# A change to a kernel

A Trainium2 kernel in Tile. Each change is traced through the code before it is run; then its result is given, and at the end why.

## The inputs

From the reference program:

~~~python
D_MODEL = 2048
BATCH = 1
SEQ = 256
DEPTH = 2
DEC_BATCH = 1
DEC_SEQ = 64
PAST_LEN = 512
CHUNK = 64
N_EVEN = (DEPTH + 1) // 2
N_ODD = DEPTH // 2
MLA_HEADS = 8
Q_RANK = 512
KV_RANK = 512
NOPE_DIM = 128
ROPE_DIM = 64
V_DIM = 128
ROPE_THETA = 10000.0
MLA_SCALE = (NOPE_DIM + ROPE_DIM) ** -0.5
MLA_QBLK = 128
MASK_NEG = -1e30
POOL_WINDOWS = (2, 4, 8, 16)
POOL_GROUPS = len(POOL_WINDOWS)
POOL_WIDTH = D_MODEL - MLA_HEADS * V_DIM
POOL_GROUP_DIM = POOL_WIDTH // POOL_GROUPS
POOL_KEEP = max(POOL_WINDOWS) - 1
IN_EVEN = Q_RANK + KV_RANK + ROPE_DIM + POOL_WIDTH
C_HEADS = 16
HEAD_F = 128
HEAD_I = D_MODEL // C_HEADS
C_FDIM = C_HEADS * HEAD_F
C_IDIM = C_HEADS * HEAD_I
IN_ODD = 2 * C_FDIM + 2 * C_IDIM
HGRN_BLK = 32
F_MIN = 1e-30
D_FF = 5632
CONV_W = 3
EPS = 1e-6
kernel_name = "mla_pool_hgrn2_convffn_stream_step"
F32 = jnp.float32
~~~

The reference program's inputs, by name, type and shape:

~~~text
x_prompt: float32 [1, 256, 2048]
x_sample: float32 [1, 64, 2048]
cache_mla_latent: float32 [1, 1, 512, 512]
cache_mla_krope: float32 [1, 1, 512, 64]
state_pool: float32 [1, 1, 15, 1024]
state_hgrn: float32 [1, 1, 16, 128, 128]
state_ffn_conv: float32 [2, 1, 2, 11264]
g_mix: float32 [2, 2048]
g_ffn: float32 [2, 2048]
g_final: float32 [2048]
w_in_a: float32 [1, 2048, 2112]
g_qa: float32 [1, 512]
w_qb: float32 [1, 512, 1536]
g_kva: float32 [1, 512]
w_uk: float32 [1, 512, 8, 128]
w_uv: float32 [1, 512, 8, 128]
w_pool: float32 [1, 4, 256, 256]
pool_scale: float32 [1, 1024]
w_out_a: float32 [1, 2048, 2048]
w_in_c: float32 [1, 2048, 8192]
lb_param: float32 [1, 2048]
g_onorm: float32 [1, 128]
w_out_c: float32 [1, 2048, 2048]
w_up: float32 [2, 2048, 11264]
conv_w: float32 [2, 3, 11264]
conv_b: float32 [2, 11264]
w_down: float32 [2, 5632, 2048]
~~~

## The kernel

This version passes the check below. Parts that the changes do not touch are left out, as marked.

~~~python
import numpy as np
import concourse.bacc as bacc
import concourse.bass as bass
import concourse.tile as tile
from concourse import mybir
from concourse.bass_utils import run_bass_kernel_spmd
F32 = mybir.dt.float32
F32R = mybir.dt.float32r
U8 = mybir.dt.uint8
AF = mybir.ActivationFunctionType
ALU = mybir.AluOpType
AX = mybir.AxisListType
P = 128
D = 2048
KD = D // P
LP, LS = 256, 64
T = LP + LS
PAST = 512
NKEY = T + PAST
DFF = 5632
MFF = DFF // P
QF = 11
NQ = MFF // QF
HEADS = 8
RD = 64
SCALE = (128 + RD) ** -0.5
CHEADS = 16
EPS = 1e-6
F_MIN = 1e-30
MASKED = -1e30
WINDOWS = (2, 4, 8, 16)
KEEP = 15
SUB = 8
CH = 8
RAW = 4
AHEAD = 3
NTILES = 6160
V_MIX, V_FFN, V_FIN, V_QA, V_KVA, V_PS, V_LB, V_ON, V_CNT, NV = 0, 32, 64, 80, 84, 88, 96, 112, 113, 129
LEVELS = (2, 4, 8, 16, 32, 64)
STACKED = (8, 9)
class Trunk:
    def __init__(self, nc, tc, io):
        self.nc, self.tc, self.io = nc, tc, io
        self.order = []
        self.uid = 0
        self.pending = []
        self.bgs = []
        self.next_hi = self.next_lo = 0
    def name(self, s="t"):
        self.uid += 1
        return f"{s}{self.uid}"
    def psum(self):
        return self.ps.tile([P, 512], F32, tag="ps", name=self.name("ps"))
    def quad(self, dt=F32):
        return self.qp.tile([P, 4, T], dt, tag="q", name=self.name("q"))
    def tmp(self, tag, shape, dt=F32, bufs=2, pool=None):
        return (pool or self.tp).tile(shape, dt, tag=tag, bufs=bufs, name=self.name(tag))
    def load_chunk(self, c):
        if c * CH >= NTILES:
            return
        t = self.wp.tile([P, CH, P], F32, tag="raw", bufs=RAW, name=self.name("raw"))
        self.nc.sync.dma_start(t, self.io["w"][c].rearrange("p (t m) -> p t m", t=CH))
        self.raw[c] = t
    def warm(self, func):
        t = self.cp.tile([P, 1], F32, tag="warm", bufs=1, name=self.name("warm"))
        self.nc.scalar.activation(t, self.eps, func)
    def split_hi(self, s):
        per = CH // SUB
        c, o = s // per, (s % per) * SUB
        hi = self.wp.tile([P, SUB, P], F32R, tag="whi", bufs=AHEAD + 1, name=self.name("whi"))
        self.nc.scalar.copy(hi, self.raw[c][:, o:o + SUB])
        self.whl[s] = [hi, None]
    def split_lo(self, s):
        per = CH // SUB
        c, o = s // per, (s % per) * SUB
        lo = self.wp.tile([P, SUB, P], F32R, tag="wlo", bufs=AHEAD + 1, name=self.name("wlo"))
        self.nc.vector.tensor_tensor(lo, self.raw[c][:, o:o + SUB], self.whl[s][0].bitcast(F32), op=ALU.subtract)
        self.whl[s][1] = lo
        if s in STACKED:
            self.nc.scalar.copy(self.whl[s][0][:, :, RD:], lo[:, :, RD:])
        if o + SUB == CH:
            del self.raw[c]
            self.load_chunk(c + RAW)
    def split_ahead(self, hi, lo):
        last = NTILES // SUB - 1
        while self.next_hi <= min(hi, last):
            self.split_hi(self.next_hi)
            self.next_hi += 1
        while self.next_lo <= min(lo, last):
            self.split_lo(self.next_lo)
            self.next_lo += 1
    def next_w(self, key, k, m):
        n = len(self.order)
        self.order.append((key, k, m))
        s, i = divmod(n, SUB)
        if i == 0:
            self.whl.pop(s - 1, None)
            self.split_ahead(s + AHEAD, s + AHEAD - 1)
        if i == 5:
            self.split_ahead(-1, s + AHEAD)
        hi, lo = self.whl[s]
        self.wpos = hi, lo, i
        return hi[:, i], lo[:, i]
    def next_w2(self, key, k, m):
        self.next_w(key, k, m)
        self.next_w(key, k, m + 1)
        hi, lo, i = self.wpos
        assert i % 2 == 1
        return tuple(t[:, i - 1:i + 1].rearrange("p a m -> p (a m)") for t in (hi, lo))
    def later(self, tiles, fn):
        self.pending.append([tiles, fn])
    def flush(self):
        while self.pending:
            todo, self.pending = self.pending, []
            for _, fn in todo:
                fn()
    def tick(self):
        for e in self.pending:
            e[0] -= 1
        due = [e for e in self.pending if e[0] <= 0]
        if due:
            self.pending = [e for e in self.pending if e[0] > 0]
            for e in due:
                e[1]()
        for e in list(self.bgs):
            e[1] -= 1
            if e[1] <= 0:
                self.step_bg(e)
    def add_bg(self, gen, delay):
        self.bgs.append([gen, delay])
    def step_bg(self, e):
        try:
            e[1] = next(e[0])
        except StopIteration:
            self.bgs.remove(e)
    def drain_bg(self):
        while self.bgs:
            self.step_bg(self.bgs[0])
    def mm(self, acc, key, k, m, xs, first, last):
        wh, wl = self.next_w(key, k, m)
        xh, xl = xs
        t = self.nc.tensor
        t.matmul(acc, wh, xh, start=first, stop=False)
        t.matmul(acc, wh, xl, start=False, stop=False)
        t.matmul(acc, wl, xh, start=False, stop=last)
        self.tick()
    def gemm(self, key, ms, ks, xs, evac, first=1, rest=1, tail=0, on_k=None, before=None):
        groups = [ms[:first]]
        i = first
        while i < len(ms):
            groups.append(ms[i:i + rest])
            i += rest
        for gi, g in enumerate(groups):
            accs = [self.psum()[:, :T] for _ in g]
            if gi == 0 and tail:
                steps = [(j, k) for j in range(len(g)) for k in ks[:-tail]]
                steps += [(j, k) for j in range(len(g)) for k in ks[-tail:]]
            else:
                steps = [(j, k) for k in ks for j in range(len(g))]
            for j, k in steps:
                if gi == 0 and on_k is not None and j == 0:
                    on_k(k)
                self.mm(accs[j], key, k, g[j], xs(k), k == ks[0], k == ks[-1])
            if gi == 0 and before is not None:
                before()
            for j, m in enumerate(g):
                evac(m, accs[j])
    def split_scaled(self, hi, lo, src, g, wait=0):
        self.nc.scalar.activation(hi, src, AF.Copy, scale=g)
        self.soon(wait, lambda: self.nc.vector.scalar_tensor_tensor(
            lo, src, g, hi.bitcast(F32), op0=ALU.mult, op1=ALU.subtract))
    def split_plain(self, hi, lo, src, wait=0):
        self.nc.scalar.copy(hi, src)
        self.soon(wait, lambda: self.nc.vector.tensor_tensor(lo, src, hi.bitcast(F32), op=ALU.subtract))
    def soon(self, wait, fn):
        if wait:
            self.later(wait, fn)
        else:
            fn()
    def new_ssq(self):
        return self.cp.tile([P, T], F32, tag="ssq", bufs=2, name=self.name("ssq"))
    def add_sq(self, ssq, src, first, wait=0):
        nc = self.nc
        if first:
            nc.scalar.activation(ssq, src, AF.Square)
        else:
            sq = self.cp.tile([P, T], F32, tag="sq", bufs=2, name=self.name("sq"))
            nc.scalar.activation(sq, src, AF.Square)
            self.soon(wait, lambda: nc.vector.tensor_add(ssq, ssq, sq))
    def halves(self, src, tag, pool):
        hi, lo = (pool.tile([P, T], F32R, tag=t, bufs=b, name=self.name(t)) for t, b in tag)
        self.split_plain(hi, lo, src)
        return hi, lo
    def sums(self, p, mat, parts):
        for i, x in enumerate(parts):
            self.nc.tensor.matmul(p, mat, x, start=i == 0, stop=i == 1)
    def std(self, parts, n):
        p = self.psum()[:, :T]
        self.sums(p, self.ones_r, parts)
        std = self.cp.tile([P, T], F32, tag="std", bufs=1, name=self.name("std"))
        self.nc.scalar.activation(std, p, AF.Sqrt, bias=self.eps, scale=1.0 / n)
        return std
    def rstd(self, std, tag="rstd", bufs=2, pool=None):
        r = (pool or self.cp).tile([P, T], F32, tag=tag, bufs=bufs, name=self.name(tag))
        self.nc.vector.reciprocal(r, std)
        return r
    def vec(self, i):
        return self.vecs[:, i:i + 1]
    def xt(self, k):
        return self.x[k // 4][:, k % 4]
    def begin_norm(self, gbase):
        self.xh = [self.quad(F32R) for _ in range(4)]
        self.xl = [self.quad(F32R) for _ in range(4)]
        self.ssq = self.new_ssq()
        self.gbase = gbase
    def prep(self, k, wait=2):
        src = self.xt(k)
        self.split_scaled(self.xh[k // 4][:, k % 4], self.xl[k // 4][:, k % 4], src, self.vec(self.gbase + k), wait)
        self.add_sq(self.ssq, src, k == 0, wait)
    def ssq_parts(self, ssq):
        return self.halves(ssq, (("sq", 2), ("sq", 2)), self.cp)
    def end_norm(self):
        parts = self.ssq_parts(self.ssq)
        def end():
            std = self.std(parts, D)
            self.later(3, lambda: setattr(self, "r", self.rstd(std)))
        self.later(4, end)
    def spread(self, held, evac, start, step):
        for i, (m, acc) in enumerate(held):
            self.later(start + step * i, lambda m=m, acc=acc: evac(m, acc))
    def xs(self, k):
        return self.xh[k // 4][:, k % 4], self.xl[k // 4][:, k % 4]
    def add_x(self, m, acc):
        self.nc.vector.tensor_add(self.xt(m), acc, self.xt(m))
    def run(self):
        nc, tc, io = self.nc, self.tc, self.io
        with (
            tc.tile_pool(name="cp", bufs=1) as self.cp,
            tc.tile_pool(name="wp", bufs=1) as self.wp,
            tc.tile_pool(name="qp", bufs=20) as self.qp,
            tc.tile_pool(name="ps", bufs=8, space=bass.MemoryType.PSUM) as self.ps,
        ):
            cp = self.cp
            self.eps = cp.tile([P, 1], F32, name="eps")
            nc.gpsimd.memset(self.eps, EPS)
            self.warm(AF.Sqrt)
            self.vecs = cp.tile([P, NV], F32, name="vecs")
            self.x = [self.quad() for _ in range(4)]
            self.raw, self.whl = {}, {}
            nc.gpsimd.dma_start(self.vecs, io["vecs"])
            self.first = []
            for i in range(2):
                t = self.wp.tile([P, CH, P], F32, tag="raw", bufs=RAW, name=self.name("raw"))
                src = io["w"][0].rearrange("p (t m) -> p t m", t=CH)
                nc.sync.dma_start(t[:, :CH // 2], src[:, i * CH // 2:(i + 1) * CH // 2])
                self.first.append(t)
                nc.sync.dma_start(self.x[0][:, i], io["x"][0, :, i])
            for k in range(2, 4):
                nc.sync.dma_start(self.x[0][:, k], io["x"][0, :, k])
            self.load_chunk(1)
            nc.sync.dma_start(self.x[1], io["x"][1])
            self.load_chunk(2)
            self.mats = cp.tile([P, 5, P], F32, name="mats")
            self.ones, self.ident, self.perm, self.fold, self.fold_perm = (self.mats[:, i] for i in range(5))
            self.layer0()
            self.ffn(0, V_MIX + KD)
            self.layer1()
            self.ffn(1, None)
            self.final()
        assert len(self.order) == NTILES, len(self.order)
    def layer0(self):
        nc, tc, io = self.nc, self.tc, self.io
        with tc.tile_pool(name="l0", bufs=1) as self.tp:
            tp = self.tp
            self.latT = tp.tile([P, 4, NKEY], F32, name="latT")
            self.kpe = tp.tile([P, NKEY], F32, name="kpe")
            self.latn = tp.tile([P, 5, 512], F32, name="latn")
            self.rope = tp.tile([P, 2, T], F32, name="rope")
            self.misc = (
                (self.latT[:, :, T:], io["latT"]),
                (self.kpe[:, T:], io["kpe"]),
                (self.latn[LS:, 0], io["latn"][LS:, 0]), (self.latn[:, 1:], io["latn"][:, 1:]),
            )
            with tc.tile_pool(name="l0a", bufs=1) as self.sp:
                ys = self.project()
                self.flush()
            with tc.tile_pool(name="l0b", bufs=1) as self.sp:
                self.attention(ys)
    def project(self):
        nc, io = self.nc, self.io
        poolst = self.sp.tile([P, 8, KEEP], F32, name="poolst")
        poolout = self.sp.tile([P, 8, 2, KEEP], F32, name="poolout")
        def load_misc():
            for dst, src in (*self.misc, (poolst, io["poolst"])):
                nc.sync.dma_start(dst, src)
        self.later(50, load_misc)
        self.begin_norm(V_MIX)
        hi = self.wp.tile([P, SUB, P], F32R, tag="whi", bufs=AHEAD + 1, name="whi_first")
        lo = self.wp.tile([P, SUB, P], F32R, tag="wlo", bufs=AHEAD + 1, name="wlo_first")
        self.whl[0] = [hi, lo]
        self.next_hi = self.next_lo = 1
        for k in range(2):
            c = slice(k * SUB // 2, (k + 1) * SUB // 2)
            raw = self.first[k][:, :SUB // 2]
            nc.scalar.copy(hi[:, c], raw)
            self.prep(k, 0)
            nc.vector.tensor_tensor(lo[:, c], raw, hi[:, c].bitcast(F32), op=ALU.subtract)
            self.load_chunk(RAW - 1 + k)
            nc.sync.dma_start(self.x[2 + k], io["x"][2 + k])
        nc.sync.dma_start(self.mats, io["mats"])
        nc.sync.dma_start(self.rope, io["rope"])
        self.split_ahead(1, 1)
        self.prep(2, 0)
        self.mats_r = self.tp.tile([P, 3, P], F32R, name="mats_r")
        self.ones_r = self.cp.tile([P, P], F32R, name="ones_r")
        def round_mats():
            nc.scalar.copy(self.ones_r, self.ones)
            nc.scalar.copy(self.mats_r, self.mats[:, 2:])
        self.later(50, round_mats)
        self.perm_r, self.fold_r, self.fold_perm_r = (self.mats_r[:, i] for i in range(3))
        def on_k(k):
            if k + 3 < KD:
                self.prep(k + 3)
        ckv = self.quad()
        st = {}
        def evac_kv(m, acc):
            if m == 0:
                st["ssq"] = self.new_ssq()
            nc.vector.tensor_tensor(ckv[:, m], acc, self.r, op=ALU.mult)
            self.add_sq(st["ssq"], ckv[:, m], m == 0, 2)
        pre = []
        self.gemm("kv", list(range(4)), list(range(KD)), self.xs, lambda m, acc: pre.append((m, acc)), first=4,
                  on_k=on_k)
        self.later(2, self.end_norm)
        self.spread(pre, evac_kv, 12, 4)
        acc = self.psum()[:, :T]
        for k in range(KD):
            w, _ = self.next_w("rope", k, 0)
            assert len(self.order) - 1 - k == STACKED[0] * SUB
            for i, x in enumerate(self.xs(k)):
                nc.tensor.matmul(acc, w, x, start=k == i == 0, stop=k == KD - 1 and i == 1)
            self.tick()
        kr = self.tmp("kr", [P, T], bufs=1)
        nc.vector.tensor_tensor(kr, acc, self.r, op=ALU.mult)
        self.later(4, lambda: self.rotate(kr, [(self.kpe[:, :T], slice(0, P), slice(0, T))], True))
        self.later(14, lambda: nc.gpsimd.dma_start(io["o_kpe"], self.kpe[:RD, :T]))
        def lat_std():
            parts = self.ssq_parts(st["ssq"])
            self.later(4, lambda: st.update(std=self.std(parts, 512)))
        def lat_norm():
            rkv = self.rstd(st["std"], tag="rkv", bufs=1, pool=self.tp)
            for m in range(4):
                nc.vector.scalar_tensor_tensor(
                    self.latT[:, m, :T], ckv[:, m], self.vec(V_KVA + m), rkv, op0=ALU.mult, op1=ALU.mult)
            nc.gpsimd.dma_start(io["o_lat"], self.latT[:, :, :T])
            self.lath, self.latl = self.quad(F32R), self.quad(F32R)
            nc.scalar.copy(self.lath[:, :, :LP], self.latT[:, :, :LP])
            self.later(4, lambda: nc.vector.tensor_tensor(
                self.latl[:, :, :LP], self.latT[:, :, :LP], self.lath[:, :, :LP].bitcast(F32), op=ALU.subtract))
        def lat_tr():
            p = self.psum()
            for m in range(4):
                nc.tensor.transpose(p[:LS, m * P:(m + 1) * P], self.latT[:, m, LP:T], self.ident)
            nc.scalar.copy(self.latn[:LS, 0], p[:LS])
        self.later(16, lat_std)
        self.later(24, lat_norm)
        self.later(48, lat_tr)
        cq = self.quad()
        sq = {}
        def evac_q(m, acc):
            if m == 0:
                sq["ssq"] = self.new_ssq()
                sq["h"], sq["l"] = self.quad(F32R), self.quad(F32R)
            nc.vector.tensor_tensor(cq[:, m], acc, self.r, op=ALU.mult)
            self.add_sq(sq["ssq"], cq[:, m], m == 0, 2)
            self.split_scaled(sq["h"][:, m], sq["l"][:, m], cq[:, m], self.vec(V_QA + m), 2)
        self.gemm("q", list(range(4)), list(range(KD)), self.xs, evac_q)
        def q_std():
            parts = self.ssq_parts(sq["ssq"])
            self.later(4, lambda: sq.update(std=self.std(parts, 512)))
        def q_norm():
            self.rq = self.rstd(sq["std"], tag="rq", bufs=1, pool=self.tp)
        self.later(8, q_std)
        self.later(15, q_norm)
        self.qn = (sq["h"], sq["l"])
        ph = [self.quad(F32R) for _ in range(2)]
        pl = [self.quad(F32R) for _ in range(2)]
        NE = KEEP + LP + KEEP + LS
        def evac_z(m, acc):
            g = m // 2
            w = WINDOWS[g]
            z = self.tmp("z", [P, NE], pool=self.sp)
            nc.gpsimd.memset(z[:, :KEEP], 0.0)
            nc.gpsimd.tensor_copy(z[:, KEEP + LP:2 * KEEP + LP], poolst[:, m])
            nc.vector.tensor_tensor(z[:, KEEP:KEEP + LP], acc[:, :LP], self.r[:, :LP], op=ALU.mult)
            nc.vector.tensor_tensor(z[:, 2 * KEEP + LP:], acc[:, LP:], self.r[:, LP:], op=ALU.mult)
            nc.gpsimd.tensor_copy(poolout[:, m, 0], z[:, LP:LP + KEEP])
            nc.gpsimd.tensor_copy(poolout[:, m, 1], z[:, NE - KEEP:])
            s, h, lo = z, 1, 0
            while h < w:
                n = self.tmp("zs", [P, NE], pool=self.sp)
                nc.vector.tensor_add(n[:, lo + h:], s[:, lo + h:], s[:, lo:NE - h])
                s, lo, h = n, lo + h, 2 * h
            p = self.tmp("p", [P, T], bufs=1, pool=self.sp)
            for a, b, o in ((KEEP, LP, 0), (2 * KEEP + LP, LS, LP)):
                nc.vector.scalar_tensor_tensor(
                    p[:, o:o + b], s[:, a:a + b], 1.0 / w, z[:, a:a + b], op0=ALU.mult, op1=ALU.subtract)
            e = w - 1
            nc.vector.tensor_tensor(p[:, :e], s[:, KEEP:KEEP + e], self.vecs[:, V_CNT:V_CNT + e], op=ALU.mult)
            nc.vector.tensor_tensor(p[:, :e], p[:, :e], z[:, KEEP:KEEP + e], op=ALU.subtract)
            self.split_plain(ph[m // 4][:, m % 4], pl[m // 4][:, m % 4], p, 2)
            if m == 1:
                nc.gpsimd.dma_start(io["o_pool"], poolout)
        self.gemm("z", [6, 7, 4, 5, 2, 3, 0, 1], list(range(KD)), self.xs, evac_z)
        yh = [self.quad(F32R) for _ in range(2)]
        yl = [self.quad(F32R) for _ in range(2)]
        def evac_p(m, acc):
            self.split_scaled(yh[m // 4][:, m % 4], yl[m // 4][:, m % 4], acc, self.vec(V_PS + m))
        for g in reversed(range(4)):
            self.gemm(f"pool{g}", [0, 1], [0, 1],
                      lambda k, g=g: (ph[g // 2][:, (2 * g + k) % 4], pl[g // 2][:, (2 * g + k) % 4]),
                      lambda m, acc, g=g: evac_p(2 * g + m, acc))
        def ys(k):
            k -= 8
            return yh[k // 4][:, k % 4], yl[k // 4][:, k % 4]
        return ys
    def rotate(self, a, outs, fold=False):
        nc = self.nc
        parts = self.halves(a, (("rt1", 1), ("rt2", 1)), self.tp)
        def turn():
            p = self.psum()[:, :T]
            self.sums(p, self.fold_perm_r if fold else self.perm_r, parts)
            src = a
            if fold:
                src = self.psum()[:, :T]
                self.sums(src, self.fold_r, parts)
            t1 = self.tmp("rt1", [P, T], bufs=1)
            t2 = self.tmp("rt2", [P, T], bufs=1)
            nc.vector.tensor_tensor(t1, src, self.rope[:, 0], op=ALU.mult)
            nc.vector.tensor_tensor(t2, p, self.rope[:, 1], op=ALU.mult)
            for dst, rows, cols in outs:
                nc.vector.tensor_add(dst, t1[rows, cols], t2[rows, cols])
        self.later(4, turn)
    def attention(self, yp):
        nc, tc, io = self.nc, self.tc, self.io
        def pool_half(a, b, **kw):
            self.gemm("wo_a", list(range(a, b)), list(reversed(range(8, 16))), yp, self.add_x, **kw)
        pool_half(0, 6, first=2, tail=2)
        bdq = self.quad()
        bd = [bdq.rearrange("p a t -> p (a t)")[:, i * 640:(i + 1) * 640] for i in range(2)]
        nc.gpsimd.memset(bdq, 0.0)
        yh = [self.quad(F32R) for _ in range(2)]
        yl = [self.quad(F32R) for _ in range(2)]
        pt = self.sp.tile([P, 11, P], F32, name="pt")
        pts = pt[:, :5]
        ptp = pt[:, 5:].rearrange("p (h i) q -> p h (i q)", h=2)
        nc.gpsimd.memset(pt[:, 4], 0.0)
        qn = self.qn
        uks = {}
        def load_uk(j):
            uks[j] = self.tmp("ukt", [P, 2, 512], bufs=1, pool=self.sp)
            nc.sync.dma_start(uks[j], io["ukT"][2 * j:2 * j + 2].rearrange("h d r -> d h r"))
        def part_a(j):
            uk = uks.pop(j)
            qq = self.quad()
            qf = qq[:, :2]
            ql = qq[:, 2:].rearrange("p a t -> p (a t)")[:, :512].rearrange("p (r h q) -> p r h q", r=4, h=2)
            kq = self.quad().rearrange("p a t -> p (a t)")
            kn = kq[:, :512].rearrange("p (h k) -> p h k", h=2)
            b = bd[j % 2]
            def evac_n(m, acc):
                nc.vector.tensor_tensor(qf[:, m % 2], acc, self.rq, op=ALU.mult)
            def evac_r(m, acc):
                kr = self.tmp("kr", [P, T], bufs=1)
                nc.vector.tensor_tensor(kr, acc, self.rq, op=ALU.mult)
                outs = []
                for h in range(2):
                    rows = slice(h * 64, (h + 1) * 64)
                    outs.append((b[rows, h * LP:(h + 1) * LP], rows, slice(0, LP)))
                    outs.append((b[rows, 2 * LP + h * LS:2 * LP + (h + 1) * LS], rows, slice(LP, T)))
                self.later(3, lambda: self.rotate(kr, outs))
            xs = lambda k: (qn[0][:, k], qn[1][:, k])
            self.gemm("qb", [2 * j, 2 * j + 1], list(range(4)), xs, evac_n)
            self.gemm("qb", [8 + j], list(range(4)), xs, evac_r)
            for hh in range(2):
                acc = self.psum()[:, :LP]
                for r in range(4):
                    wh, wl = self.next_w(f"kn{2 * j + hh}", r, 0)
                    xh, xl = self.lath[:, r, :LP], self.latl[:, r, :LP]
                    nc.tensor.matmul(acc, wh, xh, start=r == 0, stop=False)
                    nc.tensor.matmul(acc, wh, xl, start=False, stop=False)
                    nc.tensor.matmul(acc, wl, xh, start=False, stop=r == 3)
                    self.tick()
                nc.scalar.copy(kn[:, hh], acc)
                if hh == 0:
                    p = self.psum().rearrange("p (r h q) -> p r h q", r=4, h=2)
                    for r in range(4):
                        for h in range(2):
                            nc.tensor.matmul(p[:, r, h], uk[:, h, r * P:(r + 1) * P], qf[:, h, LP:],
                                             start=True, stop=True)
                    nc.vector.tensor_copy(ql, p)
            return qf, ql, kn, kq[:, 512:].rearrange("p (h k) -> p h k", h=2)
        def part_b(j, qs):
            qf, ql, kn, pp = qs
            b = bd[j % 2]
            pq = self.quad().rearrange("p a t -> p (a t)")[:, :9 * LS]
            st = self.tmp("sm", [P, 5, 8], pool=self.sp)
            finish = lambda: None
            def norm(u, v, out):
                if u == 4:
                    nc.vector.tensor_add(v[:, 4:5], v[:, 4:5], v[:, 5:6])
                nc.vector.reciprocal(v[:, 6:7], v[:, 4:5])
                nc.vector.tensor_scalar_mul(out, out, v[:, 6:7])
            for u in (4, 0, 1, 2, 3):
                v = st[:, u]
                ps = []
                if u == 4:
                    out = pq
                    for a in (LP, LP + 288):
                        p = self.psum()[:, :288]
                        for r in range(4):
                            nc.tensor.matmul(p, ql[:, r].rearrange("p h q -> p (h q)"), self.latT[:, r, a:a + 288],
                                             start=r == 0, stop=False)
                        nc.tensor.matmul(p, b[:, 2 * LP:], self.kpe[:, a:a + 288], start=False, stop=True)
                        ps.append(p)
                else:
                    h, c = divmod(u, 2)
                    n = P * (c + 1)
                    out = pp[:, h, P * c:P * c + n]
                    p = self.psum()[:, :n]
                    nc.tensor.matmul(p, qf[:, h, c * P:(c + 1) * P], kn[:, h, :n], start=True, stop=False)
                    nc.tensor.matmul(p, b[:, h * LP + c * P:h * LP + (c + 1) * P], self.kpe[:, :n],
                                     start=False, stop=True)
                    nc.vector.memset(p[:64, n - 64:], MASKED)
                    ps.append(p)
                for i, p in enumerate(ps):
                    nc.vector.reduce_max(v[:, i:i + 1], p, axis=AX.X)
                if u == 4:
                    nc.vector.tensor_max(v[:, 0:1], v[:, 0:1], v[:, 1:2])
                nc.vector.tensor_scalar_mul(v[:, 2:3], v[:, 0:1], -SCALE)
                for i, p in enumerate(ps):
                    o = out[:, i * 288:(i + 1) * 288] if u == 4 else out
                    nc.scalar.activation(o, p, AF.Exp, bias=v[:, 2:3], scale=SCALE, accum_out=v[:, 4 + i:5 + i])
                finish()
                finish = lambda u=u, v=v, out=out: norm(u, v, out)
            finish()
            return pq, pp
        def part_d(pqs):
            pq, pp = pqs
            a, b = self.psum(), self.psum()
            for i in range(4):
                nc.tensor.transpose(a[:, i * P:(i + 1) * P], pq[:, i * P:(i + 1) * P], self.ident)
            nc.tensor.transpose(b[:LS, :P], pq[:, 4 * P:], self.ident)
            nc.vector.tensor_copy(pts[:, :4], a.rearrange("p (i q) -> p i q", q=P))
            nc.scalar.copy(pts[:LS, 4], b[:LS, :P])
            for h in range(2):
                p = self.psum()
                for i in range(3):
                    nc.tensor.transpose(p[:, i * P:(i + 1) * P], pp[:, h, i * P:(i + 1) * P], self.ident)
                (nc.vector.tensor_copy, nc.scalar.copy)[h](ptp[:, h], p[:, :3 * P])
        def part_e():
            oq = self.quad(F32R).rearrange("p a t -> p (a t)")[:, :1024].rearrange("p (s c) -> p s c", s=2)
            p = self.psum()
            for r in range(4):
                for kt in range(5):
                    nc.tensor.matmul(p[:, r * P:(r + 1) * P], self.latn[:, kt, r * P:(r + 1) * P],
                                     pts[:, kt], start=kt == 0, stop=kt == 4)
            self.split_plain(oq[:, 0], oq[:, 1], p)
            return oq.rearrange("p s (r c) -> p s r c", r=4)
        def part_f(j, oq):
            accs = [self.psum()[:, :2 * P] for _ in range(3)]
            ws = []
            def three(acc, xh, xl, w, r):
                nc.tensor.matmul(acc, xh, w[0], start=r == 0, stop=False)
                nc.tensor.matmul(acc, xl, w[0], start=False, stop=False)
                nc.tensor.matmul(acc, xh, w[1], start=False, stop=r == 3)
            for r in range(4):
                ws.append(self.next_w2("uv", r, 2 * j))
                for kt in range(2):
                    c = slice(kt * P, (kt + 1) * P)
                    three(accs[kt], self.lath[:, r, c], self.latl[:, r, c], ws[r], r)
                self.tick()
                self.tick()
            v = self.quad().rearrange("p a t -> p (a t)")
            for kt in range(2):
                nc.scalar.copy(v[:, kt * 256:(kt + 1) * 256], accs[kt])
            for r in range(4):
                three(accs[2], oq[:, 0, r], oq[:, 1, r], ws[r], r)
            ysn = v[:, 512:640]
            for hh in range(2):
                r = slice(hh * LS, (hh + 1) * LS)
                nc.vector.tensor_copy(ysn[r], accs[2][r, hh * P:(hh + 1) * P])
            return v
        def part_g(j, v):
            t = self.psum()[:, :P]
            nc.tensor.transpose(t, v[:, 512:640], self.ident)
            for hh in range(2):
                h = 2 * j + hh
                y = self.psum()[:, :LP]
                vh = [v[:, kt * 256 + hh * P:kt * 256 + (hh + 1) * P] for kt in range(2)]
                nc.tensor.matmul(y, vh[0], ptp[:, hh, :LP], start=True, stop=False)
                nc.tensor.matmul(y[:, P:], vh[1], ptp[:, hh, LP:], start=False, stop=True)
                hi, lo = yh[h // 4][:, h % 4], yl[h // 4][:, h % 4]
                self.split_plain(hi[:, LP:], lo[:, LP:], t[:, hh * LS:(hh + 1) * LS])
                self.split_plain(hi[:, :LP], lo[:, :LP], y)
        load_uk(0)
        ql = part_a(0)
        load_uk(1)
        pool_half(6, 10)
        pq = part_b(0, ql)
        pool_half(10, 12)
        for j in range(4):
            if j < 3:
                ql = part_a(j + 1)
                if j < 2:
                    load_uk(j + 2)
            else:
                pool_half(14, 15)
            if j:
                part_g(j - 1, v)
            part_d(pq)
            if j == 0:
                pool_half(12, 14)
            if j < 3:
                pq = part_b(j + 1, ql)
            else:
                pool_half(15, KD)
            oq = part_e()
            v = part_f(j, oq)
        ys = lambda k: (yh[k // 4][:, k % 4], yl[k // 4][:, k % 4])
        accs = [self.psum()[:, :T] for _ in range(4)]
        for k in range(6):
            for m in range(4):
                self.mm(accs[m], "wo_a", k, m, ys(k), k == 0, False)
        part_g(3, v)
        self.begin_norm(V_FFN)
        def evac(m, acc):
            self.add_x(m, acc)
            self.prep(m)
        acc4 = self.psum()[:, :T]
        for k in range(6):
            self.mm(acc4, "wo_a", k, 4, ys(k), k == 0, False)
        for m in range(4):
            for k in (6, 7):
                self.mm(accs[m], "wo_a", k, m, ys(k), False, k == 7)
            evac(m, accs[m])
        for k in (6, 7):
            self.mm(acc4, "wo_a", k, 4, ys(k), False, k == 7)
        evac(4, acc4)
        self.gemm("wo_a", list(range(5, KD)), list(range(8)), ys, evac)
        self.flush()
    def ffn(self, l, next_g):
        nc, tc, io = self.nc, self.tc, self.io
        with tc.tile_pool(name=f"ffn{l}", bufs=1) as self.tp:
            cw = self.tp.tile([P, 2 * MFF, 6], F32, name=self.name("cw"))
            nc.gpsimd.dma_start(cw, io["conv"][l])
            cs = self.tp.tile([P, 2 * MFF, 2, 2], F32, name=self.name("cs"))
            NE = 4 + T
            held = {}
            def conv(m, acc):
                hx = self.tmp("hx", [P, NE], bufs=4)
                nc.gpsimd.memset(hx[:, 0:2], 0.0)
                nc.gpsimd.tensor_copy(hx[:, 2 + LP:4 + LP], cw[:, m, 4:6])
                nc.vector.tensor_tensor(hx[:, 2:2 + LP], acc[:, :LP], self.r[:, :LP], op=ALU.mult)
                nc.vector.tensor_tensor(hx[:, 4 + LP:], acc[:, LP:], self.r[:, LP:], op=ALU.mult)
                nc.gpsimd.tensor_copy(cs[:, m, 0], hx[:, LP:LP + 2])
                nc.gpsimd.tensor_copy(cs[:, m, 1], hx[:, NE - 2:])
                c = self.tmp("c", [P, NE - 2], bufs=4)
                nc.scalar.activation(c, hx[:, 2:], AF.Identity, bias=cw[:, m, 3:4], scale=cw[:, m, 2:3])
                return hx, c
            def taps(m, hx, c):
                nc.vector.scalar_tensor_tensor(c, hx[:, 1:NE - 1], cw[:, m, 1:2], c, op0=ALU.mult, op1=ALU.add)
                nc.vector.scalar_tensor_tensor(c, hx[:, :NE - 2], cw[:, m, 0:1], c, op0=ALU.mult, op1=ALU.add)
            def evac_up(m, acc):
                hx, c = conv(m, acc)
                def rest_a():
                    taps(m, hx, c)
                    s = self.tmp("sa", [P, NE - 2])
                    nc.scalar.activation(s, c, AF.Silu)
                    held[m] = s
                def rest_b(uh=uh, ul=ul):
                    taps(m, hx, c)
                    s = held.pop(m - MFF)
                    u = self.tmp("u", [P, T])
                    nc.vector.tensor_tensor(u[:, :LP], s[:, :LP], c[:, :LP], op=ALU.mult)
                    nc.vector.tensor_tensor(u[:, LP:], s[:, LP + 2:], c[:, LP + 2:], op=ALU.mult)
                    i = (m - MFF) % QF
                    self.split_plain(uh[i // 4][:, i % 4], ul[i // 4][:, i % 4], u, 2)
# ... lines 689 to 695 left out
                    def hold(m, acc):
                        pre.append((m, acc))
# ... lines 698 to 712 left out
                def evac_down(m, acc):
                    self.add_x(m, acc)
                    if last:
                        if next_g is not None:
                            self.prep(m)
                        else:
                            self.final_tile(m)
# ... lines 720 to 724 left out
    def layer1(self):
        nc, tc, io = self.nc, self.tc, self.io
        with tc.tile_pool(name="l1", bufs=1) as self.tp:
            tp = self.tp
            self.masks = tp.tile([P, 5, 32], U8, name="masks")
# ... lines 730 to 732 left out
            self.vz = tp.tile([P, 2, P], F32, name="vz")
            nc.gpsimd.memset(self.vz, 0.0)
            lbs = tp.tile([P, 4, CHEADS], F32, name="lbs")
# ... lines 736 to 765 left out
                def rest_f():
                    k = d["hk"] = self.tmp("hk", [P, 2 * T], bufs=2)
                    for j in range(2):
                        h, c = 2 * pr + j, slice(j * T, (j + 1) * T)
                        nc.vector.tensor_scalar(s[:, c], s[:, c], oml[:, h:h + 1], lb[:, h:h + 1],
                                                op0=ALU.mult, op1=ALU.add)
                    nc.vector.tensor_scalar_max(t, s, F_MIN)
                    nc.vector.tensor_scalar(k, s, -1.0, 1.0, op0=ALU.mult, op1=ALU.add)
                def rest_qg():
                    nc.vector.tensor_tensor(t, t, s, op=ALU.mult)
# ... lines 776 to 793 left out
            def evac2(m, acc):
                self.add_x(m, acc)
                self.prep(m)
            self.gemm("wo_c", list(range(KD)), list(range(8, 16)), ys, evac2)
            self.flush()
    def hgrn(self, pr, d):
        while self.turn_of < pr:
            yield 1
        yield from self.recur(pr, d)
        self.turn_of = pr + 1
    def recur(self, pr, d):
        nc, io = self.nc, self.io
        NW = 5
# ... lines 807 to 813 left out
        def win(t, w):
            return t[:, w * P:(w + 1) * P]
        def five(fn):
            a, b = self.psum(), self.psum()
            for w in (0, 1, 3, 4, 2):
                fn(a[:, w * P:(w + 1) * P] if w < 4 else b[:, :P], w)
            return a.rearrange("p (w c) -> p w c", c=P), b[:, :P].rearrange("p (w c) -> p w c", c=P)
        def block(i, n=32):
            return slice(i * n, (i + 1) * n)
        def level(kk, qq):
            p = self.psum()
            for w in range(NW):
                for g in range(4):
                    nc.tensor.matmul(p[block(g), block(w)], win(kk, w)[:, block(g)], win(qq, w)[:, block(g)],
                                     start=True, stop=True)
            return p[:, :NW * 32].rearrange("p (w c) -> p w c", c=32)
        def cross32(kk, qq):
            p = self.psum()
            for w in range(NW):
                for g in (0, 2):
                    nc.tensor.matmul(p[block(g), block(w)], win(kk, w)[:, block(g)], win(qq, w)[:, block(g + 1)],
                                     start=True, stop=True)
            return p[:, :NW * 32].rearrange("p (w c) -> p w c", c=32)
        def cross64(kk, qq):
            p = self.psum()
            for i in range(2):
                for g in range(4):
                    w = 3 * (g // 2) + i
                    nc.tensor.matmul(p[block(g), block(i, 64)], win(kk, w)[:, block(g % 2)], win(qq, w)[:, 64:],
                                     start=True, stop=True)
            return p[:, :P].rearrange("p (i c) -> p i c", c=64)
        def place(i, p):
            nc.vector.copy_predicated(ad, self.masks[:, i:i + 1].to_broadcast([P, NW, 32]), p)
# ... lines 847 to 850 left out
            def moves():
                for i in range(4):
                    for g in range(4):
                        h = (g + i) % 4
                        o, t = dst[block(g), :, block(h)], tb[block(h), :, block(g)]
                        if g % 2 or (i % 2 and g):
                            nc.scalar.copy(o, t)
                            yield 1
                        else:
                            nc.gpsimd.tensor_copy(o, t)
            return dst, moves()
        def pairs(t):
            return t.rearrange("p (b two) -> p b two", two=2)
# ... lines 864 to 873 left out
        kb = self.tmp("hk2", [P, 2 * T], bufs=1)
# ... lines 875 to 880 left out
        def factors(hb):
            nonlocal tot
            nb = T // hb
            tv = tot.rearrange("p (b two) -> p b two", two=2)
            tot = self.tmp(f"tot{hb}", [P, nb], bufs=1)
            nc.vector.tensor_tensor(tot, tv[:, :, 0], tv[:, :, 1], op=ALU.mult)
            return tv, (((0, 2), (3, 5)) if hb == 64 else ((0, nb),))
        def scale(hb, tv, ranges, src, dst, half):
            sv, dv = (t.rearrange("p (b two h) -> p b two h", two=2, h=hb) for t in (src, dst))
            for a, b in ranges:
                if dst is not src:
                    nc.scalar.copy(dv[:, a:b, 1 - half], sv[:, a:b, 1 - half])
                nc.vector.tensor_tensor(dv[:, a:b, half], sv[:, a:b, half],
                                        tv[:, a:b, 1 - half:2 - half].to_broadcast([P, b - a, hb]), op=ALU.mult)
        def two(hb, qa, ka, qn, kn, first):
            for p in first:
                p()
# ... lines 898 to 920 left out
        def put32():
            place(4, p0)
            for g in (0, 2):
                nc.scalar.copy(at[block(g), :, block(g + 1)], p1[block(g)])
# ... lines 925 to 968 left out
        def out(o, w):
            nc.tensor.matmul(o, at[:, w], vt[:, w], start=True, stop=w in (0, 3))
            if w in (1, 4):
                nc.tensor.matmul(o, win(q, w), s1[:, w // 3], start=False, stop=True)
            if w == 2:
                for j in range(2):
                    nc.tensor.matmul(o[block(j, LS)], q[:, LP + j * LS:LP + (j + 1) * LS], s0[:, j], start=False, stop=True)
# ... lines 976 to 980 left out
        st = self.tmp("ost", [P, 3, 8], bufs=1)
# ... lines 982 to 991 left out
        nc.vector.scalar_tensor_tensor(g, y, self.vec(V_ON), g, op0=ALU.mult, op1=ALU.mult)
        g = d["hg"]
        parts = []
# ... lines 995 to 997 left out
        for hi, lo, src in parts:
            nc.scalar.copy(hi, src)
        yield 3
        for hi, lo, src in parts:
            nc.vector.tensor_tensor(lo, src, hi.bitcast(F32), op=ALU.subtract)
    def final_tile(self, m):
        src, dst, g = self.xt(m), self.xg[m // 4][:, m % 4], self.vec(V_FIN + m)
        if m < KD - 1:
            self.add_sq(self.ssq, src, m == 0)
            self.nc.scalar.activation(dst, src, AF.Copy, scale=g)
            return
        self.sq_last = self.cp.tile([P, T], F32, tag="sq", bufs=2, name="sq_last")
        self.nc.scalar.activation(self.sq_last, src, AF.Square)
        self.nc.vector.tensor_scalar_mul(dst, src, g)
    def final(self):
        nc, io = self.nc, self.io
# ... lines 1014 to 1016 left out
        banks = {}
        def sum_up(sq, first):
            for (a, n), p in zip(chunks, sums):
                t.matmul(p[:n, :1], sq[:, a:a + n], self.ones[:, :1], start=first, stop=not first)
        def turn(i, c):
            a, n = chunks[c]
            p = banks[i, c] = self.psum()
            for j in range(4):
                t.transpose(p[:n, j * P:(j + 1) * P], self.xg[i][:, j, a:a + n], self.ident)
        rr = self.cp.tile([P, 2, 3], F32, name="rr")
# ... lines 1027 to 1030 left out
        def factor(c):
            (a, n), p = chunks[c], sums[c]
            nc.scalar.activation(rr[:n, 0, c:c + 1], p[:n, :1], AF.Sqrt, bias=self.eps[:n], scale=1.0 / D)
            nc.vector.reciprocal(rr[:n, 1, c:c + 1], rr[:n, 0, c:c + 1])
# ... lines 1035 to 1054 left out
    mats = np.zeros((P, 5, P), np.float32)
# ... lines 1056 to 1073 left out
def columns(v):
    return np.asarray(v, np.float32).reshape(-1, P).T
def kernel(x_prompt, x_sample, cache_mla_latent, cache_mla_krope, state_pool, state_hgrn, state_ffn_conv,
           g_mix, g_ffn, g_final, w_in_a, g_qa, w_qb, g_kva, w_uk, w_uv, w_pool, pool_scale, w_out_a,
           w_in_c, lb_param, g_onorm, w_out_c, w_up, conv_w, conv_b, w_down):
    A = np.asarray
    mats, rope, masks = constants()
    xT = np.concatenate([A(x_prompt)[0], A(x_sample)[0]]).T
    cl, ck = A(cache_mla_latent)[0, 0], A(cache_mla_krope)[0, 0]
    sp = A(state_pool)[0, 0]
# ... lines 1084 to 1127 left out
    io = {n: nc.dram_tensor(n, a.shape, mybir.dt.from_np(a.dtype), kind="ExternalInput").ap() for n, a in ins.items()}
    io["w"] = nc.dram_tensor("w", (NTILES // CH, P, CH * P), F32, kind="ExternalInput").ap()
    for n, s in outs.items():
        io[n] = nc.dram_tensor(n, s, F32, kind="ExternalOutput").ap()
# ... lines 1132 to 1141 left out
    lat = r["o_lat"].transpose(1, 0, 2).reshape(512, T).T
    kpe = r["o_kpe"].T
# ... lines 1144 to 1146 left out
    C = np.ascontiguousarray
# ... lines 1148 to 1155 left out
~~~

## The check

Each version is built for the chip and then run in the instruction-level simulator with its race detector on. The run must end, and the outputs must be finite and agree with the reference within bounds. A version can fail by a data race, a semaphore race, a deadlock, NaN or inf, wrong values, a read of memory that it has not written, or a refusal by the build. The simulator fills memory that was never written with NaN and refuses most reads of bytes that still belong to an earlier tile. Tile gives a tile its slot at its first write; tiles of one tag take their slots in the order in which the code first writes them, while other ready work may be reordered; a deadlock over slots is found when the kernel is built.

## Change 1, to the kernel above

~~~diff
--- before.py
+++ after.py
@@ -17,6 +17,7 @@
 T = LP + LS
 PAST = 512
 NKEY = T + PAST
+NS = LS + PAST
 DFF = 5632
 MFF = DFF // P
 QF = 11
@@ -260,8 +261,8 @@
             self.load_chunk(1)
             nc.sync.dma_start(self.x[1], io["x"][1])
             self.load_chunk(2)
-            self.mats = cp.tile([P, 5, P], F32, name="mats")
-            self.ones, self.ident, self.perm, self.fold, self.fold_perm = (self.mats[:, i] for i in range(5))
+            self.mats = cp.tile([P, 2, P], F32, name="mats")
+            self.ones, self.ident = (self.mats[:, i] for i in range(2))
             self.layer0()
             self.ffn(0, V_MIX + KD)
             self.layer1()
@@ -272,12 +273,13 @@
         nc, tc, io = self.nc, self.tc, self.io
         with tc.tile_pool(name="l0", bufs=1) as self.tp:
             tp = self.tp
-            self.latT = tp.tile([P, 4, NKEY], F32, name="latT")
+            self.keys = [tp.tile([P, 4, NS], F32R, name=f"keys{i}") for i in range(2)]
             self.kpe = tp.tile([P, NKEY], F32, name="kpe")
             self.latn = tp.tile([P, 5, 512], F32, name="latn")
             self.rope = tp.tile([P, 2, T], F32, name="rope")
+            self.mats_r = tp.tile([P, 3, P], F32R, name="mats_r")
             self.misc = (
-                (self.latT[:, :, T:], io["latT"]),
+                (self.keys[1][:, :, LS:].bitcast(F32), io["latT"]),
                 (self.kpe[:, T:], io["kpe"]),
                 (self.latn[LS:, 0], io["latn"][LS:, 0]), (self.latn[:, 1:], io["latn"][:, 1:]),
             )
@@ -293,7 +295,16 @@
         def load_misc():
             for dst, src in (*self.misc, (poolst, io["poolst"])):
                 nc.sync.dma_start(dst, src)
+        def key_hi(r, a, b, src):
+            nc.scalar.copy(self.keys[0][:, r, a:b], src)
+        def key_lo(r, a, b, src):
+            nc.vector.tensor_tensor(
+                self.keys[1][:, r, a:b], src, self.keys[0][:, r, a:b].bitcast(F32), op=ALU.subtract)
         self.later(50, load_misc)
+        for r in range(4):
+            for i, part in enumerate((key_hi, key_lo)):
+                self.later(112 + 8 * r + 4 * i, lambda r=r, part=part: part(
+                    r, LS, NS, self.keys[1][:, r, LS:].bitcast(F32)))
         self.begin_norm(V_MIX)
         hi = self.wp.tile([P, SUB, P], F32R, tag="whi", bufs=AHEAD + 1, name="whi_first")
         lo = self.wp.tile([P, SUB, P], F32R, tag="wlo", bufs=AHEAD + 1, name="wlo_first")
@@ -307,15 +318,15 @@
             nc.vector.tensor_tensor(lo[:, c], raw, hi[:, c].bitcast(F32), op=ALU.subtract)
             self.load_chunk(RAW - 1 + k)
             nc.sync.dma_start(self.x[2 + k], io["x"][2 + k])
-        nc.sync.dma_start(self.mats, io["mats"])
+        nc.sync.dma_start(self.mats, io["mats"][:, :2])
+        nc.sync.dma_start(self.mats_r.bitcast(F32), io["mats"][:, 2:])
         nc.sync.dma_start(self.rope, io["rope"])
         self.split_ahead(1, 1)
         self.prep(2, 0)
-        self.mats_r = self.tp.tile([P, 3, P], F32R, name="mats_r")
         self.ones_r = self.cp.tile([P, P], F32R, name="ones_r")
         def round_mats():
             nc.scalar.copy(self.ones_r, self.ones)
-            nc.scalar.copy(self.mats_r, self.mats[:, 2:])
+            nc.scalar.copy(self.mats_r, self.mats_r.bitcast(F32))
         self.later(50, round_mats)
         self.perm_r, self.fold_r, self.fold_perm_r = (self.mats_r[:, i] for i in range(3))
         def on_k(k):
@@ -348,19 +359,22 @@
             parts = self.ssq_parts(st["ssq"])
             self.later(4, lambda: st.update(std=self.std(parts, 512)))
         def lat_norm():
-            rkv = self.rstd(st["std"], tag="rkv", bufs=1, pool=self.tp)
+            rkv = self.rstd(st["std"])
             for m in range(4):
                 nc.vector.scalar_tensor_tensor(
-                    self.latT[:, m, :T], ckv[:, m], self.vec(V_KVA + m), rkv, op0=ALU.mult, op1=ALU.mult)
-            nc.gpsimd.dma_start(io["o_lat"], self.latT[:, :, :T])
+                    ckv[:, m], ckv[:, m], self.vec(V_KVA + m), rkv, op0=ALU.mult, op1=ALU.mult)
+            nc.gpsimd.dma_start(io["o_lat"], ckv)
             self.lath, self.latl = self.quad(F32R), self.quad(F32R)
-            nc.scalar.copy(self.lath[:, :, :LP], self.latT[:, :, :LP])
+            nc.scalar.copy(self.lath[:, :, :LP], ckv[:, :, :LP])
             self.later(4, lambda: nc.vector.tensor_tensor(
-                self.latl[:, :, :LP], self.latT[:, :, :LP], self.lath[:, :, :LP].bitcast(F32), op=ALU.subtract))
+                self.latl[:, :, :LP], ckv[:, :, :LP], self.lath[:, :, :LP].bitcast(F32), op=ALU.subtract))
+            every = slice(0, 4)
+            self.later(6, lambda: key_hi(every, 0, LS, ckv[:, :, LP:]))
+            self.later(10, lambda: key_lo(every, 0, LS, ckv[:, :, LP:]))
         def lat_tr():
             p = self.psum()
             for m in range(4):
-                nc.tensor.transpose(p[:LS, m * P:(m + 1) * P], self.latT[:, m, LP:T], self.ident)
+                nc.tensor.transpose(p[:LS, m * P:(m + 1) * P], ckv[:, m, LP:], self.ident)
             nc.scalar.copy(self.latn[:LS, 0], p[:LS])
         self.later(16, lat_std)
         self.later(24, lat_norm)
@@ -464,7 +478,9 @@
             uk = uks.pop(j)
             qq = self.quad()
             qf = qq[:, :2]
-            ql = qq[:, 2:].rearrange("p a t -> p (a t)")[:, :512].rearrange("p (r h q) -> p r h q", r=4, h=2)
+            pq = self.quad().rearrange("p a t -> p (a t)")
+            ql = [t.rearrange("p (r h q) -> p r h q", r=4, h=2).bitcast(F32R)
+                  for t in (qq[:, 2:].rearrange("p a t -> p (a t)")[:, :512], pq[:, 640:1152])]
             kq = self.quad().rearrange("p a t -> p (a t)")
             kn = kq[:, :512].rearrange("p (h k) -> p h k", h=2)
             b = bd[j % 2]
@@ -498,12 +514,13 @@
                         for h in range(2):
                             nc.tensor.matmul(p[:, r, h], uk[:, h, r * P:(r + 1) * P], qf[:, h, LP:],
                                              start=True, stop=True)
-                    nc.vector.tensor_copy(ql, p)
-            return qf, ql, kn, kq[:, 512:].rearrange("p (h k) -> p h k", h=2)
+                    self.split_plain(*ql, p)
+            return qf, ql, kn, pq, kq[:, 512:].rearrange("p (h k) -> p h k", h=2)
         def part_b(j, qs):
-            qf, ql, kn, pp = qs
+            qf, ql, kn, pq, pp = qs
             b = bd[j % 2]
-            pq = self.quad().rearrange("p a t -> p (a t)")[:, :9 * LS]
+            pq = pq[:, :9 * LS]
+            qh, qw = ([t[:, r].rearrange("p h q -> p (h q)") for r in range(4)] for t in ql)
             st = self.tmp("sm", [P, 5, 8], pool=self.sp)
             finish = lambda: None
             def norm(u, v, out):
@@ -511,17 +528,19 @@
                     nc.vector.tensor_add(v[:, 4:5], v[:, 4:5], v[:, 5:6])
                 nc.vector.reciprocal(v[:, 6:7], v[:, 4:5])
                 nc.vector.tensor_scalar_mul(out, out, v[:, 6:7])
-            for u in (4, 0, 1, 2, 3):
+            for u in (0, 4, 1, 2, 3):
                 v = st[:, u]
                 ps = []
                 if u == 4:
                     out = pq
-                    for a in (LP, LP + 288):
+                    for a in (0, 288):
                         p = self.psum()[:, :288]
                         for r in range(4):
-                            nc.tensor.matmul(p, ql[:, r].rearrange("p h q -> p (h q)"), self.latT[:, r, a:a + 288],
-                                             start=r == 0, stop=False)
-                        nc.tensor.matmul(p, b[:, 2 * LP:], self.kpe[:, a:a + 288], start=False, stop=True)
+                            kh, kl = (t[:, r, a:a + 288] for t in self.keys)
+                            nc.tensor.matmul(p, qh[r], kh, start=r == 0, stop=False)
+                            nc.tensor.matmul(p, qh[r], kl, start=False, stop=False)
+                            nc.tensor.matmul(p, qw[r], kh, start=False, stop=False)
+                        nc.tensor.matmul(p, b[:, 2 * LP:], self.kpe[:, LP + a:LP + a + 288], start=False, stop=True)
                         ps.append(p)
                 else:
                     h, c = divmod(u, 2)
~~~

### Trace

1. The diff in order.
 - `NS = 576` is added. `mats` shrinks to 2 slots, and `perm`, `fold` and `fold_perm` as F32 views go.
 - `latT` [P,4,832] is replaced by `keys[0]` and `keys[1]`, F32R [P,4,576]. `mats_r` moves up in pool `l0`, and the past latents are loaded into `keys[1][:, :, LS:]`.
 - `key_hi`/`key_lo` are added, with eight delayed calls at ticks 112 to 140.
 - `mats_r` is filled by DMA and rounded in place.
 - `lat_norm` uses the shared tag `rstd`, normalises `ckv` in place, and the store, the transposes and the splits read `ckv`.
 - `part_a` takes a third quad `pq`, holding the low half of `ql` at 640:1152.
 - `part_b` takes units in order 0, 4, 1, 2, 3 and does three F32R matmuls per `r`.

2. Who writes the key bytes? Columns 64:576 of `keys[1]` come from `load_misc` at tick 50. `key_hi` for `r` runs at 112+8r and `key_lo` at 116+8r, so r=0 gives 112/116, r=2 gives 128/132 and r=3 gives 136/140. The kv gemm gives 64 ticks, rope 16, q 64, so tick 112 is inside q, after the load was traced. Tile therefore sees DMA write, then read, then overwrite. `key_lo` reads and writes the same elements of `keys[1]` at the same index, a full overlap with no shift. The default `r` and `part` arguments bind each lambda correctly.

3. Columns 0:64: `lat_norm` runs 24 ticks after rope, `key_hi(every, 0, LS, ...)` 6 later and `key_lo` 10 later. Both sides are [P,4,64]. All 576 columns of both tiles thus have a writer, and `self.flush()` after `project()` runs any remainder before `attention`. No column is unwritten.

4. Index agreement in the scores: formerly `latT[:, r, a:a+288]` with a = 256 and 544 paired with `kpe` at the same columns. Now a = 0 and 288 with `kpe[:, LP + a:...]`, so 256:544 and 544:832. Keys 0:64 are the sample latents (`latT` 256:320) and 64:576 the past (320:832). The pairing is unchanged.

5. Does in-place `ckv` destroy something still needed? Its raw values feed `add_sq`, whose Squares are traced by the spread at 12, 16, 20, 24 with a 16-tick rope loop in between; `lat_std` comes 16 ticks after rope. Every square precedes the in-place write in code, and Tile keeps the write-after-read. `lat_tr` at 48 comes after `lat_norm` at 24 and reads `ckv[:, m, LP:]`, 64 columns, normalised. `o_lat` receives [P,4,320] as before. In-place full overlap is harmless here.

6. `rstd` has two slots in `cp`. Slot one holds `self.r`, in use through z; `rkv` is the second write, and the next is the FFN norm long afterwards. Both fit.

7. Quads in `project`: x 4, xh/xl 8, `ckv` 1, lath/latl 2, cq 1, qn 2 make 18 of 20 at the worst of q. `ckv`'s last readers come about 48 ticks into q, and cq ends with q, so z starts with 16 and the four ph/pl reach 20. Each first write has a slot, at worst after a wait on earlier work that does not need z.

8. Quads in `attention`, where `pq` now arrives earlier. Base: x 4, pool y 4, `bdq` 1, qn 2, lath/latl 2 = 13. After `part_f(0)` remain v0, pq1, kq1: 16. `part_a(2)` adds qq2, kq2, pq2: 19. `part_g(0)` first writes yh[0] (20) and yl[0] (21). One over 20: does it deadlock?

9. The yl[0] write waits for a release. v0's readers are the transpose into `t` and the four `vh` matmuls, none of which reads yh or yl. They need PSUM tiles t, y for hh=0 and y for hh=1, three of eight banks; `part_a(2)` banks have been evacuated, and its `rotate` runs at 3+4 ticks within the 8 kn ticks. So TensorE finishes with v0 even while VectorE waits, and v0 releases the slot. No cycle closes.

10. The other trips: j=0 reaches 18 in `part_a(1)`. At j=2, after `part_f(1)`: 15 + kq2, pq2, v1 = 18; qq3 makes 19 and kq3 20, and pq3 would be 21, but qn's last readers are the `qb` matmuls earlier in the same `part_a(3)`, so two slots come back. At j=3 qn is gone and yh[1], yl[1] fit.

11. `pq` layout: scores use 0:576, the low half 640:1152, quad length 1280, all disjoint. qq's upper half is 640 long with 512 used. The low half is written by `split_plain(*ql, p)` with one PSUM input, matching [P,4,2,64] shapes, before `part_b(j)` reads it. The pq bytes transposed in `part_d` are 0:576 only, all written by Exp.

12. Matmul legality: stationary qh[r] is [P,128] F32R, moving is [P,288] F32R, both rounded by F32R-typed writes; a final F32 pair adds to the same bank. 288 fp32 columns fit the 512-column bank. The Trainium skill has the group clear bits once with its first matmul; here `start=r == 0` occurs only on the first of the 13. Each p has its own bank. Whether the builder objects to F32R views whose bytes an F32 DMA wrote earlier, the Trainium skill does not say; the last writer is the rounding copy.

13. `mats_r`: DMA fills 1536 bytes from `io["mats"][:, 2:]`, and the copy at tick 50 rounds in place, before `rotate`, which first runs after rope. The two DMAs cover the mats slots 0:5. F32 to F32 view, so there is no cast on the sync queue. Lines of `layer1` and `final` are partly left out, yet the printed uses are `ones` and `ident` only.

14. Part_b order 0, 4, 1, 2, 3: unit 0 reads kn[:, 0] and `b`, both written in `part_a`. `finish` binds u, v and out per unit, and v[:, 5:6] is added only for u == 4. Accuracy: hi·hi + hi·lo + lo·hi is the scheme that every call of `gemm` uses here.

15. Space: keys add 18432 − 13312 = 5120 bytes, `mats` gives back 1536 and `rkv` 1280, net +2304 per partition in layer 0; the total cannot be formed from the printed lines.

16. Weighing: the riskiest access is the yl[0] first write at 21 quads, closed by the `vh` matmuls freeing v0. The residual risks are space and the typed in-place rounding. The forecast is that the check passes.

Verdict before the run: it passes the check (chance of passing: 80 in 100).

### Result

The version was refused by the build.

~~~text
ValueError: Not enough space for pool "l0b" with 9.8125 kb per partition, max_allocated=0 in MemoryType.SB. There was 8.71875 kb per partition left
  Pool allocated at kernel.py:289
  line 1154, in kernel: trunk.run()
  line 239, in run: tc.tile_pool(name="cp", bufs=1) as self.cp,
~~~

## Trying a fix

The message refuses pool `l0b`: it needs 9.8125 kb per partition and 8.71875 kb is left. The demand recounts exactly: `pt` 11·128·4 = 5632 bytes, one `ukt` 4096, two `sm` of 160 each, 10048 in all. The change did not enlarge that pool. In the pools still open around it, `keys` takes 18432 bytes where `latT` took 13312, while `mats` returns 1536 and `rkv` 1280, a net 2304. The 8928 bytes left were therefore 11232 before, and the lines that create `keys` set the refusal off. The repair has to supply 1120 bytes. `rq` owns a 1280-byte slot in `l0`, but it can follow `rkv` in the two slots of `rstd`: `rkv` is last read in `lat_norm`, during q, and `rq` is written during z. Returning only the fold matrices, 1024 bytes, would fall short.

~~~diff
--- before.py
+++ after.py
@@ -394,5 +394,5 @@
             self.later(4, lambda: sq.update(std=self.std(parts, 512)))
         def q_norm():
-            self.rq = self.rstd(sq["std"], tag="rq", bufs=1, pool=self.tp)
+            self.rq = self.rstd(sq["std"])
         self.later(8, q_std)
         self.later(15, q_norm)
~~~

Removing tag `rq` leaves 10208 bytes for the 10048 of `l0b`, 160 to spare. The third `rstd` write finds `rkv` finished. The next `rstd` tile likely comes in the FFN, after the last `qb` read. What remains is what the refusal hid: the 21st quad and the F32R views first filled by F32 DMAs. Chance of passing: 77 in 100.

The patched version was refused by the build.

~~~text
DOES NOT COMPILE: [INTERNAL_ERROR] [NCC_INLA001] Unhandled exception with message: === BIR verification failed ===
Reason: Instruction output is consumed by FP32r matmult I-585 but is not rounded to FP32r
Instruction: I-137
Opcode: DMACopy
Instruction Source: (DMACopy: I-137)Source Kernel "kernel:"File "kernel.py",line 322
Output index: 0
Argument AP:
Access Pattern: [[384,128],[1,384]]
Offset: 0
Memory Location: {mats_r_101}@SB<0,213760>(128x1536)#Internal DebugInfo: <mats_r_101||[128, 3, 128]>
[cut]
~~~

### A second try, on top of the first

The first fault is gone: the pools now fit, and a fault the refusal hid shows. The verifier names DMACopy I-137, kernel line 322, whose output in `mats_r` (128x1536) FP32r matmul I-585 consumes unrounded; the rest is cut. The later in-place `nc.scalar.copy` does not excuse that DMA. The change's `self.mats_r.bitcast(F32)` load set it off; `keys[1][:, :, LS:]` repeats the slip. Repair: land both loads in F32 tiles and round into F32R tiles. A 1536-byte stage brings `l0a` to 9888 of 10208 bytes. The latents need 2048 floats, so two quads. In case the verifier judges whole tiles, `ql`, which shares `qq` and `pq` with F32 writers, gets one F32R quad; `pq` takes the upper 640 of `qq`.

~~~diff
--- before.py
+++ after.py
@@ -280,5 +280,4 @@
             self.mats_r = tp.tile([P, 3, P], F32R, name="mats_r")
             self.misc = (
-                (self.keys[1][:, :, LS:].bitcast(F32), io["latT"]),
                 (self.kpe[:, T:], io["kpe"]),
                 (self.latn[LS:, 0], io["latn"][LS:, 0]), (self.latn[:, 1:], io["latn"][:, 1:]),
@@ -293,6 +292,9 @@
         poolst = self.sp.tile([P, 8, KEEP], F32, name="poolst")
         poolout = self.sp.tile([P, 8, 2, KEEP], F32, name="poolout")
+        past = [self.quad().rearrange("p a t -> p (a t)")[:, :2 * PAST].rearrange("p (r k) -> p r k", r=2)
+                for _ in range(2)]
         def load_misc():
-            for dst, src in (*self.misc, (poolst, io["poolst"])):
+            lats = [(past[i], io["latT"][:, 2 * i:2 * i + 2]) for i in range(2)]
+            for dst, src in (*lats, *self.misc, (poolst, io["poolst"])):
                 nc.sync.dma_start(dst, src)
         def key_hi(r, a, b, src):
@@ -305,5 +307,5 @@
             for i, part in enumerate((key_hi, key_lo)):
                 self.later(112 + 8 * r + 4 * i, lambda r=r, part=part: part(
-                    r, LS, NS, self.keys[1][:, r, LS:].bitcast(F32)))
+                    r, LS, NS, past[r // 2][:, r % 2]))
         self.begin_norm(V_MIX)
         hi = self.wp.tile([P, SUB, P], F32R, tag="whi", bufs=AHEAD + 1, name="whi_first")
@@ -320,5 +322,6 @@
             nc.sync.dma_start(self.x[2 + k], io["x"][2 + k])
         nc.sync.dma_start(self.mats, io["mats"][:, :2])
-        nc.sync.dma_start(self.mats_r.bitcast(F32), io["mats"][:, 2:])
+        mats_f = self.sp.tile([P, 3, P], F32, name="mats_f")
+        nc.sync.dma_start(mats_f, io["mats"][:, 2:])
         nc.sync.dma_start(self.rope, io["rope"])
         self.split_ahead(1, 1)
@@ -327,5 +330,5 @@
         def round_mats():
             nc.scalar.copy(self.ones_r, self.ones)
-            nc.scalar.copy(self.mats_r, self.mats_r.bitcast(F32))
+            nc.scalar.copy(self.mats_r, mats_f)
         self.later(50, round_mats)
         self.perm_r, self.fold_r, self.fold_perm_r = (self.mats_r[:, i] for i in range(3))
@@ -479,7 +482,7 @@
             qq = self.quad()
             qf = qq[:, :2]
-            pq = self.quad().rearrange("p a t -> p (a t)")
-            ql = [t.rearrange("p (r h q) -> p r h q", r=4, h=2).bitcast(F32R)
-                  for t in (qq[:, 2:].rearrange("p a t -> p (a t)")[:, :512], pq[:, 640:1152])]
+            pq = qq[:, 2:].rearrange("p a t -> p (a t)")
+            lq = self.quad(F32R).rearrange("p a t -> p (a t)")
+            ql = [lq[:, i * 512:(i + 1) * 512].rearrange("p (r h q) -> p r h q", r=4, h=2) for i in range(2)]
             kq = self.quad().rearrange("p a t -> p (a t)")
             kn = kq[:, :512].rearrange("p (h k) -> p h k", h=2)
~~~

Every printed writer of `mats_r`, `keys` and `ql` now has an F32R output. In q the quads reach exactly 20: x 4, xh and xl 8, stages 2, `ckv`, `cq`, qn 2, `lath` and `latl`. The stages are last read at tick 140, before z starts at 144, so the four ph and pl quads fit. Attention keeps three quads per trip. The mixed F32R and F32 accumulation group and the attention slot wait remain unproved, but each looks sound. Chance of passing: 78 in 100.

The patched version passed the check.

The run confirms that all hunks together pass the check; the patched version was not run on a chip. No run tested the `keys` or the `lq` hunk alone, so neither is proven necessary, and the verifier's way of judging whole tiles stays open. The patch cures both faults for the check. It gives up the in-place rounding and the direct load into `keys[1]`, and holds two more quads as stages.

## Why change 1 failed

Pools that are open at once share the space of each partition, so a pool can be refused for bytes that a pool around it has gained. Before the change 1184 bytes were spare.

The second fault has its own rule, shown by the verifier: a matmul with F32R operands needs a DMA from a kernel input that it is traced to, as here, to write F32R, and a later rounding copy over the same bytes does not clear the earlier F32 write. Before the change the matrices were loaded into F32 `mats` and rounded into a separate tile, and `latT` fed its matmuls as F32.

On a chip. The build refuses this version, so no program exists and nothing reaches a chip.

The trace in hindsight. Step 15 went wrong. It found the growth correctly, "net +2304 per partition in layer 0", then stopped at "the total cannot be formed from the printed lines".

The tiles open in layer 0 are nearly all printed. In bytes, with tiles padded to 32: `wp` 49152, `qp` 20·5120 = 102400, "l0" 41216 after the change, "l0b" 10048, and the printed `cp` tiles 11136. The sum is 213952. The Trainium skill gives about 208 KiB usable, 212992 bytes, so the printed tiles alone are 960 over, and tiles in unseen lines could only add to that. The shortfall that the build found is 160 more.

Step 12 met the second fault and let it go, on the ground that "the last writer is the rounding copy". Step 13 took the in-place rounding of `mats_r` as sound because the copy comes before `rotate`. The build refused that very load.

Step 16 listed both space and the typed rounding only as residual risks and ranked the quad count first. The patched version regroups the attention quads but keeps three per trip, and it built without a deadlock.

To carry over. When a change enlarges a tile in a pool that stays open while a later pool opens, add up every open pool in bytes against the usable partition space, even when the enlarged pool is not the one being opened; printed tiles alone may already exceed it. When it loads F32 data through a view of an F32R tile, check every writer of the tile that an F32R matmul reads, not just the last.
